# A change to a kernel

A Trainium2 kernel in raw Bass. Each change is traced through the code before it is run; then its result is given, and at the end why.

## The inputs

From the reference program:

~~~python
D_MODEL = 1024
BATCH = 1
SEQ = 256
DEPTH = 2
HEAD_DIM = 64
MOBA_HEADS = 8
DSA_HEADS = 8
MOBA_BLOCK = 256
MOBA_TOPK = 3
MOBA_QCHUNK = 32
DSA_TOPK = 256
DSA_QBLOCK = 128
IDX_HEADS = 4
IDX_DIM = 64
REL_BUCKETS = 32
REL_MAX_DIST = 1024
MLA_HEADS = 16
MLA_Q_RANK = 384
MLA_KV_RANK = 256
MLA_NOPE = 64
MLA_ROPE = 32
MLA_V = 64
MLA_QK = MLA_NOPE + MLA_ROPE
MLA_QBLOCK = 128
ROPE_BASE = 10000.0
D_FF_DENSE = 2816
N_EXPERTS = 8
TOP_K = 2
D_FF_EXPERT = 3584
EPS = 1e-6
EVEN_IN_SIZES = [MOBA_HEADS * HEAD_DIM] * 3 + [DSA_HEADS * HEAD_DIM] * 3 + [IDX_HEADS * IDX_DIM, IDX_DIM, IDX_HEADS]
D_IN_EVEN = sum(EVEN_IN_SIZES)
ODD_IN_SIZES = [MLA_Q_RANK, MLA_KV_RANK, MLA_ROPE]
D_IN_ODD = sum(ODD_IN_SIZES)
kernel_name = "hybrid_moba_dsa_mla_moe"
_drawn_inputs = setup_inputs
def setup_inputs(seed: int = 0) -> dict:
    key = jax.random.key(seed)
    ks = iter(jax.random.split(key, 40))
    f32 = jnp.float32
    def w(shape, fan_in):
        return jax.random.normal(next(ks), shape, f32) * (fan_in ** -0.5)
    def gain(shape):
        return 1.0 + 0.1 * jax.random.normal(next(ks), shape, f32)
    NE = (DEPTH + 1) // 2
    NO = DEPTH // 2
    return {
        "x": jax.random.normal(next(ks), (BATCH, SEQ, D_MODEL), f32),
        "rel_bias": 0.5 * jax.random.normal(next(ks), (REL_BUCKETS, MOBA_HEADS + DSA_HEADS), f32),
        "mix_norm_e": gain((NE, D_MODEL)),
        "w_in_e": w((NE, D_MODEL, D_IN_EVEN), D_MODEL),
        "moba_q_norm": gain((NE, HEAD_DIM)),
        "moba_k_norm": gain((NE, HEAD_DIM)),
        "dsa_q_norm": gain((NE, HEAD_DIM)),
        "dsa_k_norm": gain((NE, HEAD_DIM)),
        "w_out_e": w((NE, (MOBA_HEADS + DSA_HEADS) * HEAD_DIM, D_MODEL), (MOBA_HEADS + DSA_HEADS) * HEAD_DIM),
        "ffn_norm_e": gain((NE, D_MODEL)),
        "w_gate_e": w((NE, D_MODEL, D_FF_DENSE), D_MODEL),
        "w_up_e": w((NE, D_MODEL, D_FF_DENSE), D_MODEL),
        "w_down_e": w((NE, D_FF_DENSE, D_MODEL), D_FF_DENSE),
        "mix_norm_o": gain((NO, D_MODEL)),
        "w_in_o": w((NO, D_MODEL, D_IN_ODD), D_MODEL),
        "q_a_norm": gain((NO, MLA_Q_RANK)),
        "kv_a_norm": gain((NO, MLA_KV_RANK)),
        "w_uq": w((NO, MLA_Q_RANK, MLA_HEADS * MLA_QK), MLA_Q_RANK),
        "w_ukv": w((NO, MLA_KV_RANK, MLA_HEADS * (MLA_NOPE + MLA_V)), MLA_KV_RANK),
        "mla_q_norm": gain((NO, MLA_QK)),
        "mla_k_norm": gain((NO, MLA_QK)),
        "w_out_o": w((NO, MLA_HEADS * MLA_V, D_MODEL), MLA_HEADS * MLA_V),
        "ffn_norm_o": gain((NO, D_MODEL)),
        "w_router": w((NO, D_MODEL, N_EXPERTS), D_MODEL),
        "b_router": 0.01 * jax.random.normal(next(ks), (NO, N_EXPERTS), f32),
        "w_gate_o": w((NO, N_EXPERTS, D_MODEL, D_FF_EXPERT), D_MODEL),
        "w_up_o": w((NO, N_EXPERTS, D_MODEL, D_FF_EXPERT), D_MODEL),
        "w_down_o": w((NO, N_EXPERTS, D_FF_EXPERT, D_MODEL), D_FF_EXPERT),
    }
def setup_inputs(seed=0):
    import zlib
    import numpy as np
    out = dict(_drawn_inputs(seed))
    spreads = {}
    factors = {}
    for name, (base, spread) in spreads.items():
        noise = np.random.default_rng([zlib.crc32(name.encode()), seed]).standard_normal(out[name].shape)
        drawn = base * np.exp(spread * noise) if base else spread * noise
        out[name] = __import__('jax').numpy.asarray(drawn.astype(out[name].dtype))
    for name, factor in factors.items():
        out[name] = (out[name] * factor).astype(out[name].dtype)
    return out
~~~

## The kernel

This version passes the check below. Parts that the changes do not touch are left out, as marked.

~~~python
import concourse.bass as bass
from concourse import mybir
from contextlib import ExitStack
P = 128
S = 256
TT = S // P
D = 1024
DC = D // P
HD = 64
NH = 16
IDXH = 4
BUCKETS = 32
FFD = 2816
QR, KVR, ROPE = 384, 256, 32
QKD = 96
NE = 8
FFE = 3584
DSA_KEEP = 64
EPS = 1e-6
MASKED = -1e30
TAKEN = -3e38
K_ID, K_IOTA, K_TRI, K_ONES = 0, 128, 256, 384
# ... lines 23 to 28 left out
STG = 3
CW = 2048
NT = 512
G_MIX_E, G_FFN_E, G_MIX_O, G_FFN_O, G_QA, G_KVA, G_HEAD, G_MLA, G_ROWS = 0, 8, 16, 24, 32, 35, 37, 41, 43
IDXW = IDXH * HD + HD + IDXH
FF_TILES = -(-FFD // NT)
# ... lines 35 to 39 left out
def hybrid_trunk(nc, x, rel_bias, mix_norm_e, w_in_e, moba_q_norm, moba_k_norm, dsa_q_norm,
# ... lines 41 to 45 left out
    def rows(w, r0, k, c0, n):
        return w[0][r0:r0 + k * P, c0:c0 + n].rearrange("(k p) n -> p k n", p=P)
    chunks = []
    def plan(aps):
        first = len(chunks)
        chunks.extend(aps)
        return first
    IN_TILES = [(6 * NT, IDXW)] + [(n * NT, NT) for n in range(6)]
    IN_TURN = [0, 1, 2, None, 3, 4, None]
# ... lines 55 to 62 stand in the diff
    C_HEADS = plan([a for g in range(GROUPS) for a in
                    (rows(w_uq, 0, 3, g * GH * QKD, GH * QKD), rows(w_ukv, 0, 2, g * GH * P, GH * P))])
    C_OUTO = plan([rows(w_out_o, kh * 512, 4, n * NT, NT) for n in range(2) for kh in range(2)])
    C_ROUTE = plan([rows(w_router, 0, DC, 0, NE)])
    C_MOE = len(chunks)
    with ExitStack() as ctx:
        sems = {}
        def sem(name):
            if name not in sems:
                sems[name] = ctx.enter_context(nc.semaphore(name))
            return sems[name]
        def sb(name, shape, dt=f32):
            return ctx.enter_context(nc.sbuf_tensor(name, shape, dt))
# ... lines 76 to 78 left out
        X = sb("X", [P, TT, D])
        a_hi = sb("a_hi", [P, DC, S], f32r)
        a_lo = sb("a_lo", [P, DC, S], f32r)
        cst = sb("cst", [P, K_ALL])
# ... lines 83 to 89 stand in the diff
        pos = sb("pos", [P, TT, 2 * NE])
        comb = sb("comb", [P, TT, NE])
        need = sb("need", [1, NE + 1], i32)
        ident = cst[:, K_ID:K_ID + P]
# ... lines 94 to 98 left out
        def place(at, name, shape, dt=f32):
# ... lines 100 to 104 left out
        xn, z = place(0, "xn", [P, TT, D])
        v0, _ = place(0, "v0", [P, TT, NH * HD])
# ... lines 107 to 114 left out
        idxn, z1 = place(z, "idxn", [P, TT, 384])
# ... lines 116 to 122 left out
        grow, _ = place(z - 512, "grow", [G_ROWS, P])
# ... lines 124 to 126 left out
        sg, z = place(z, "sg", [P, TT, NT])
        hn, z = place(z, "hn", [P, 2, TT, NT])
# ... lines 129 to 136 left out
        kpe, z = place(z, "kpe", [P, TT, ROPE])
# ... lines 138 to 140 left out
        ffg, _ = place(z, "ffg", [P, D])
# ... lines 142 to 144 left out
        h_hi, z = place(z0, "h_hi", [P, TT, D], f32r)
        h_lo, z = place(z, "h_lo", [P, TT, D], f32r)
# ... lines 147 to 158 left out
        PS = ctx.enter_context(nc.psum_tensor("PS", [P, 8, NT], f32))
        bias_dram = nc.dram_tensor("bias_scratch", [16, LOG], f32)
        raw_full = [sem(f"raw_full{i}") for i in range(RAW)]
        hi_done, lo_done, mm_done = sem("hi_done"), sem("lo_done"), sem("mm_done")
        FB0 = [sum(w // 256 for w in FF_W[:j]) for j in range(FF_TILES + 1)]
        N_GAINS = 6 + 4
# ... lines 165 to 179 stand in the diff
                    sp.dma_start(bias_in[:, 0:LOG], buckets).then_inc(sem("buckets_in"), 16)
                    sp.dma_start(bias_in[0:BUCKETS, LOG:LOG + 16], rel_bias).then_inc(sem("buckets_in"), 16)
                if c >= RAW:
                    sp.wait_ge(lo_done, c - RAW + 1)
# ... lines 184 to 217 left out
        def _(act):
            nsplit = [0]
            def split(c):
# ... lines 221 to 223 left out
                if c >= STG:
                    act.wait_ge(mm_done, c - STG + 1)
                n = chunks[c].shape[1] * chunks[c].shape[2]
                nc.scalar.activation(w_hi[:, c % STG, 0:n], raw[:, c % RAW, 0:n], ACT.Copy).then_inc(hi_done, 1)
# ... lines 228 to 271 stand in the diff
                        h = h0 + s - 3
# ... lines 273 to 277 left out
                    if s < n:
                        h = h0 + s
                        act.wait_ge(sem("at_max"), h + 1)
                        nc.scalar.activation(logits[:, h % 4, 0:P], logits[:, h % 4, 0:P], ACT.Exp,
                                             bias=nm[:, h, 0:1], accum_out=rs[:, h, 0:1]).then_inc(sem("at_exp"), 1)
                        nc.scalar.activation(logits[:, h % 4, P:LOG], logits[:, h % 4, P:LOG], ACT.Exp,
                                             bias=nm[:, h, 1:2], accum_out=rs[:, h, 1:2]).then_inc(sem("at_exp"), 1)
                    if s >= 4 and (h0 + s - 4) % 2:
                        h = h0 + s - 4
# ... lines 287 to 293 stand in the diff
                    act.wait_ge(sem("qk_tr"), 2 * m + half + 1)
                    bank = 4 + 2 * (m % 2) + half
                    src = PS[:, bank, :].rearrange("p (d t) -> p d t", d=2)
# ... lines 297 to 307 left out
            for n in range(7):
# ... lines 309 to 316 left out
                    act.wait_ge(sem("qk_ms"), m)
# ... lines 318 to 320 left out
                if n == 2:
                    for h in range(IDXH):
                        act.wait_ge(sem("idx_mm"), h + 1)
                        if h >= 2:
                            act.wait_ge(sem("idx_acc"), 2 * (h - 1))
# ... lines 326 to 333 stand in the diff
                    nc.scalar.activation(act_hi[:, 2 * k:2 * k + 2, :],
                                         PS[:, 4 + k % 4, :].rearrange("p (d t) -> p d t", d=2), ACT.Copy)\
                        .then_inc(sem("ff_hi"), 1)
            for k in range(4 * FF_TILES + 4):
                split_to(max(nsplit[0], C_FF + k + 1))
# ... lines 339 to 352 stand in the diff
                    bank, off = ((4, 0), (4, S), (5, 0), (6, 0), (6, S))[d]
                    act.wait_ge(sem("lat_tr"), bank - 3)
                    nc.scalar.activation(lat_hi[:, d, :], PS[:, bank, off:off + S], ACT.Copy,
                                         scale=gain[:, G_QA + d:G_QA + d + 1]).then_inc(sem("lat_hi"), 1)
            act.wait_ge(mm_done, C_LAT + 2)
            for t in range(TT):
                nc.scalar.activation(sq1[:, t * QR:(t + 1) * QR], PS[:, t, 0:QR], ACT.Square,
                                     accum_out=st[:, 24 + t:25 + t]).then_inc(sem("lat_ss"), 1)
            act.wait_ge(sem("lat_ms"), 1)
            nc.scalar.activation(st[:, 34:36], st[:, 30:32], ACT.Sqrt).then_inc(sem("lat_rt"), 1)
# ... lines 363 to 372 stand in the diff
            lat_evac((3, 4))
            split_to(C_HEADS + 3)
# ... lines 375 to 380 left out
            for g in range(GROUPS):
# ... lines 382 to 400 left out
                split_to(C_HEADS + 2 * g + 5)
            group_evac(GROUPS - 2, 1)
# ... lines 403 to 410 stand in the diff
                act.wait_ge(mm_done, c - STG + 1 + i * EXPERT_CHUNKS)
                nc.scalar.activation(w_hi[:, c % STG, :], raw[:, c % RAW, :], ACT.Copy).then_inc(hi_done, 1)
# ... lines 413 to 480 left out
        def _(dve):
            steps = [0]
            def step(ins):
                steps[0] += 1
                ins.then_inc(sem("dve_step"), 1)
                dve.wait_ge(sem("dve_step"), steps[0])
# ... lines 487 to 494 left out
            def split_to(c):
                while nsplit[0] < c:
                    split(nsplit[0])
            def gains():
                dve.wait_ge(sem("gain_tr"), 1)
                nc.vector.tensor_copy(gain[:, 0:G_ROWS], PS[:, 0, 0:G_ROWS]).then_inc(sem("gain_copy"), 1)
                dve.wait_ge(sem("gain_copy"), 1)
                nc.vector.tensor_scalar(gain[:, G_ROWS:G_ROWS + 4], gain[:, G_HEAD:G_HEAD + 4], HD ** -0.5, None, ALU.mult)\
                    .then_inc(sem("gain_set"), 1)
# ... lines 504 to 547 stand in the diff
                        h = h0 + s
# ... lines 549 to 551 left out
                        bank = PS[:, 4 + h % 2, :]
                        for t, (a, b) in enumerate(((0, P), (P, LOG))):
                            out, top = logits[:, h % 4, a:b], nm[:, h, 2 + t:3 + t]
                            if bias and h >= 8:
                                ins = nc.vector.tensor_tensor(out, bank[:, a:b], brev[:, h, 0:b - a][:, ::-1], ALU.add)
# ... lines 557 to 575 left out
                    if s >= 5 and (h0 + s - 5) % 2:
                        h = h0 + s - 5
                        dve.wait_ge(sem("at_ohi"), h // 2 + 1)
                        nc.vector.tensor_tensor(a_lo[:, h // 2 % 8, :], PS[:, h // 2 % 2, 0:S], a_hi[:, h // 2 % 8, :],
# ... lines 580 to 586 stand in the diff
                    nc.vector.max(top8[:, 0:8], score[:, 0:P])
                    step(nc.vector.max(top8[:, 8:16], score[:, P:LOG]))
                    nc.vector.match_replace(score[:, 0:P], top8[:, 0:8], score[:, 0:P], TAKEN)
                    step(nc.vector.match_replace(score[:, P:LOG], top8[:, 8:16], score[:, P:LOG], TAKEN))
            for n in range(7):
                split_to(min(C_IN + 2 * n + 4, C_OUTE + 1))
                dve.wait_ge(mm_done, C_IN + 2 * n + 2)
                pair = PS[:, 2 * (n % 2):2 * (n % 2) + 2, :]
                m = IN_TURN[n]
                if m:
                    dve.wait_ge(sem("sq_set"), m)
# ... lines 598 to 605 stand in the diff
                        dve.wait_ge(sem("qk_tr"), 2 * (m - 1))
                    nc.vector.tensor_tensor(qn[:, m % 2, :, :].rearrange("p t (h d) -> p t h d", d=HD),
                                            pair.rearrange("p t (h d) -> p t h d", d=HD),
# ... lines 609 to 622 stand in the diff
                    dve.wait_ge(sem("cst_in"), 16)
# ... lines 624 to 638 left out
            heads(0, NH, lg, True)
# ... lines 640 to 654 stand in the diff
                    nc.vector.tensor_tensor(act_lo[:, 2 * k:2 * k + 2, :],
                                            PS[:, 4 + k % 4, :].rearrange("p (d t) -> p d t", d=2),
                                            act_hi[:, 2 * k:2 * k + 2, :], ALU.subtract).then_inc(sem("ff_lo"), 1)
            for k in range(4 * FF_TILES + 4):
                split_to(max(nsplit[0], C_FF + k + 1))
                if k % 4 == 1 and k >= 5:
                    j = (k - 5) // 4
                    w = FF_W[j]
                    dve.wait_ge(sem("gate_read"), j + 1)
# ... lines 664 to 671 stand in the diff
            dve.wait_ge(sem("down_half"), 1)
            residual(0, PS[:, 0:2, :])
# ... lines 674 to 680 stand in the diff
                    bank, off = ((4, 0), (4, S), (5, 0), (6, 0), (6, S))[d]
                    dve.wait_ge(sem("lat_hi"), (2, 2, 3, 5, 5)[d])
                    nc.vector.scalar_tensor_tensor(out=lat_lo[:, d, :], in0=PS[:, bank, off:off + S],
                                                   scalar=gain[:, G_QA + d:G_QA + d + 1],
# ... lines 685 to 691 stand in the diff
                ins = nc.vector.tensor_scalar(latn[:, t, 0:QR], PS[:, t, 0:QR], st[:, 44 + t:45 + t], None, ALU.mult)
            ins.then_inc(sem("lat_n"), 1)
# ... lines 694 to 704 stand in the diff
            split_to(C_HEADS + 3)
            dve.wait_ge(sem("gbc_in"), 32)
            for b, at in enumerate((K_COS, K_SIN)):
                for s in range(2):
                    tab = cst[:, at:at + TT * 16].rearrange("p (t n) -> p t n", t=TT)
                    ins = nc.vector.tensor_tensor(rtab[:, s, b, :, :].rearrange("p t (a n) -> p t a n", a=2),
# ... lines 711 to 719 left out
            for g in range(GROUPS):
# ... lines 721 to 755 left out
                for b in range(2):
                    ins = nc.vector.tensor_tensor(r2[b], xq, rtab[:, 0, b, :, :].unsqueeze(2).to_broadcast([P, TT, GH, ROPE]),
# ... lines 758 to 760 left out
                nc.vector.tensor_tensor(xq[:, :, :, 16:32], r2[0][:, :, :, 16:32], r2[1][:, :, :, 0:16], ALU.add)\
# ... lines 762 to 777 stand in the diff
            nc.vector.tensor_reduce(st[:, 40:42], R(0), AX.X, ALU.max)
# ... lines 779 to 782 left out
            step(nc.vector.tensor_tensor(F(1), F(1), F(2), ALU.add))
# ... lines 784 to 789 stand in the diff
            step(nc.vector.tensor_tensor(R(7), R(7), R(6), ALU.mult))
# ... lines 791 to 920 left out
            pool.wait_ge(sem("resid"), 4)
# ... lines 922 to 926 left out
            pool.wait_ge(sem("hnat_lo"), 2)
# ... lines 928 to 931 left out
        def _(pe):
            def product(dst, xh, xl, wh, wl, first, last):
                nc.tensor.matmul(dst, xh, wh, start=first, stop=False)
                nc.tensor.matmul(dst, xh, wl, start=False, stop=False)
                return nc.tensor.matmul(dst, xl, wh, start=False, stop=last)
            def chunk(c, kn, n, body):
                pe.wait_ge(lo_done, c + 1)
# ... lines 939 to 969 stand in the diff
# ... lines 970 to 986 left out
                    if s >= 4:
# ... lines 988 to 993 left out
# ... lines 994 to 1003 stand in the diff
                if m >= 2:
                    pe.wait_ge(sem("qk_evac"), 2 * (m - 1))
                for half in range(2):
                    bank = 4 + 2 * (m % 2) + half
# ... lines 1008 to 1015 left out
                    pe.wait_ge(sem("tile_read"), n + 1)
# ... lines 1017 to 1019 left out
                    pe.wait_ge(sem("tile_read"), n - 1)
# ... lines 1021 to 1041 left out
            pe.wait_ge(sem("tile_read"), 7)
            pe.wait_ge(sem("qk_evac"), 10)
            def r0(h):
                return HD * (h % 2)
            heads(0, NH, lambda h, t: qT0[r0(h):r0(h) + HD, h // 2, t * P:(t + 1) * P],
# ... lines 1047 to 1055 stand in the diff
                    if k >= 4:
                        pe.wait_ge(sem("ff_lo"), k - 3)
                    for d in range(2):
                        for t in range(TT):
                            f = (2 * (k - FB0[j]) + d) * P
# ... lines 1061 to 1072 stand in the diff
            for q in range(FFD // 256):
                pe.wait_ge(sem("ff_lo"), q + 1)
                def body(hi, lo):
                    for half in range(2):
                        cols = slice(half * NT, (half + 1) * NT)
                        for t in range(TT):
                            for k in range(2):
                                f = 2 * q + k
                                xs = [a[:, f, t * P:(t + 1) * P] for a in (act_hi, act_lo)]
                                ins = product(PS[:, 2 * half + t, :], *xs, hi[:, k, cols], lo[:, k, cols],
                                              f == 0, f == FFD // P - 1)
                        if half == 0 and q == FFD // 256 - 1:
                            ins.then_inc(sem("down_half"), 1)
                    return ins
# ... lines 1087 to 1095 stand in the diff
                    for t in range(TT):
# ... lines 1097 to 1135 left out
            heads(NH, NH, lambda h, t: qkT[0:QKD, h - NH, t * P:(t + 1) * P],
# ... lines 1137 to 1145 stand in the diff
            sel = [rt[:, 6, t * NE:(t + 1) * NE] for t in range(TT)]
# ... lines 1147 to 1151 left out
            pe.wait_ge(sem("hnat_lo"), 2)
# ... lines 1153 to 1204 left out
                    def body(hi, lo):
                        for kk in range(4):
                            dc = 4 * kh + kk
                            ins = product(PS[:, 2 * w + j % 2, :], a_hi[:, dc, 0:P], a_lo[:, dc, 0:P],
                                          hi[:, kk, :], lo[:, kk, :], dc == 0, dc == DC - 1)
                        return ins
# ... lines 1211 to 1223 left out
                    def body(hi, lo):
                        for kk in range(2):
                            f = 2 * q + kk
                            for half in range(2):
                                cols = slice(half * NT, (half + 1) * NT)
                                ins = product(PS[:, 2 + half, :], e_hi[:, f, :], e_lo[:, f, :],
                                              hi[:, kk, cols], lo[:, kk, cols], f == 0, f == FFE // P - 1)
                        return ins
# ... lines 1232 to 1278 left out
    half = ROPE // 2
# ... lines 1280 to 1300 left out
    consts, buckets = shape_constants()
# ... lines 1302 to 1310 left out
~~~

## The check

Each version is built for the chip and then run in the instruction-level simulator with its race detector on. The run must end, and the outputs must be finite and agree with the reference within bounds. A version can fail by a data race, a semaphore race, a deadlock, NaN or inf, wrong values, a read of memory that it has not written, or a refusal by the build. The simulator fills memory that was never written with NaN and refuses most reads of bytes that still belong to an earlier tile.

## Change 1, to the kernel above

~~~diff
--- before.py
+++ after.py
@@ -55,8 +55,8 @@
     C_IN = plan([rows(w_in_e, kh * 512, 4, c, n) for c, n in IN_TILES for kh in range(2)])
     C_OUTE = plan([rows(w_out_e, kh * 512, 4, n * NT, NT) for n in range(2) for kh in range(2)])
     FF_W = [min(NT, FFD - j * NT) for j in range(FF_TILES)]
-    C_FF = plan([rows(w, kh * 512, 4, j * NT, FF_W[j]) for j in range(FF_TILES)
-                 for w in (w_gate_e, w_up_e) for kh in range(2)])
+    C_FF = plan([rows((w_gate_e, w_up_e)[u], kh * 512, 4, j * NT, FF_W[j]) for j in range(FF_TILES)
+                 for u, kh in (((0, 0), (0, 1), (1, 0), (1, 1)) if j else ((0, 0), (1, 0), (0, 1), (1, 1)))])
     C_FD = plan([rows(w_down_e, q * 256, 2, 0, D) for q in range(FFD // 256)])
     LAT = [(0, QR), (QR, KVR + ROPE)]
     C_LAT = plan([rows(w_in_o, kh * 512, 4, c, n) for c, n in LAT for kh in range(2)])
@@ -83,7 +83,7 @@
         gain = sb("gain", [P, G_ROWS + 5])
         gate_bias = sb("gate_bias", [P, NE])
         st = sb("st", [P, 96])
-        nst = sb("nst", [P, 4, 13])
+        nst = sb("nst", [P, 4, 15])
         nm = sb("nm", [P, 2 * NH, 4])
         top8 = sb("top8", [P, 16])
         rs = sb("rs", [P, 2 * NH, 4])
@@ -165,15 +165,10 @@
         block = ctx.enter_context(nc.Block())
         @block.sync
         def _(sp):
-            sp.dma_start(X[:, :, :], x[0].rearrange("(t p) d -> p t d", p=P)).then_inc(sem("x_in"), 16)
-            sp.dma_start(ident, consts[:, K_ID:K_ID + P]).then_inc(sem("id_in"), 16)
-            for r0, src in ((G_MIX_E, mix_norm_e), (G_FFN_E, ffn_norm_e), (G_MIX_O, mix_norm_o),
-                            (G_FFN_O, ffn_norm_o), (G_QA, q_a_norm), (G_KVA, kv_a_norm)):
-                n = src.shape[1] // P
-                sp.dma_start(grow[r0:r0 + n, :], src[0].rearrange("(r p) -> r p", p=P)).then_inc(sem("gains_in"), 16)
-            for m, src in enumerate((moba_q_norm, moba_k_norm, dsa_q_norm, dsa_k_norm)):
-                sp.dma_start(grow[G_HEAD + m:G_HEAD + m + 1, :].rearrange("r (a n) -> r a n", a=2),
-                             src.unsqueeze(1).to_broadcast([1, 2, HD])).then_inc(sem("gains_in"), 16)
+            for half in range(2):
+                cols = slice(half * NT, (half + 1) * NT)
+                sp.dma_start(X[:, :, cols], x[0].rearrange("(t p) d -> p t d", p=P)[:, :, cols])\
+                    .then_inc(sem(f"x_in{half}"), 16)
             for c, src in enumerate(chunks):
                 if c == 2:
                     sp.dma_start(cst[:, P:K_ALL], consts[:, P:K_ALL]).then_inc(sem("cst_in"), 16)
@@ -228,44 +223,27 @@
             def split_to(c):
                 while nsplit[0] < c:
                     split(nsplit[0])
-            def norm(q):
-                if q == 0:
-                    act.wait_ge(sem("spare_set"), 1)
-                nc.scalar.activation(nst[:, q, 12:13], nst[:, q, 12:13], ACT.Sqrt)
-                if q == 0:
-                    act.wait_ge(sem("x_in"), 16)
-                for half in range(2):
-                    cols = slice(half * NT, (half + 1) * NT)
-                    if q:
-                        act.wait_ge(sem("resid"), 2 * (q - 1) + half + 1)
-                    for t in range(TT):
-                        nc.scalar.activation(xn[:, t, cols], X[:, t, cols], ACT.Square,
-                                             accum_out=nst[:, q, 2 * half + t:2 * half + t + 1]).then_inc(sem("norm_ss"), 1)
-                act.wait_ge(sem("norm_ms"), q + 1)
-                nc.scalar.activation(nst[:, q, 8:10], nst[:, q, 6:8], ACT.Sqrt).then_inc(sem("norm_rt"), 1)
-                if q < 3:
-                    act.wait_ge(sem("norm_rc"), q + 1)
-                    for half in range(2):
-                        cols = slice(half * NT, (half + 1) * NT)
-                        nc.scalar.activation(xn[:, 1, cols], X[:, 1, cols], ACT.Copy, scale=nst[:, q, 11:12])\
-                            .then_inc(sem("norm_xn1"), 1)
-                if q == 0:
-                    act.wait_ge(sem("gain_set"), 1)
-                for c in range(4):
+            def norm_evac(q, half):
+                for c in (2 * half, 2 * half + 1):
                     act.wait_ge(sem("norm_t"), 4 * q + c + 1)
-                    if q == 3:
-                        nc.scalar.activation(a_hi[:, 2 * c:2 * c + 2, :],
-                                             PS[:, 4 + c, :].rearrange("p (d t) -> p d t", d=2), ACT.Copy)\
-                            .then_inc(sem("norm_hi"), 2)
-                        continue
                     for d in range(2):
                         dc = 2 * c + d
                         nc.scalar.activation(a_hi[:, dc, :], PS[:, 4 + c, d * S:(d + 1) * S], ACT.Copy,
                                              scale=gain[:, 8 * q + dc:8 * q + dc + 1]).then_inc(sem("norm_hi"), 1)
-                if q == 3:
-                    act.wait_ge(sem("hn_set"), 4)
-                    for t in range(TT):
-                        nc.scalar.activation(h_hi[:, t, :], xn[:, t, :], ACT.Copy).then_inc(sem("hnat_hi"), 1)
+            def norm_squares(q, half):
+                if q:
+                    act.wait_ge(sem("resid"), 2 * (q - 1) + half + 1)
+                else:
+                    act.wait_ge(sem(f"x_in{half}"), 16)
+                cols = slice(half * NT, (half + 1) * NT)
+                for t in range(TT):
+                    nc.scalar.activation(xn[:, t, cols], X[:, t, cols], ACT.Square,
+                                         accum_out=nst[:, q, 2 * half + t:2 * half + t + 1]).then_inc(sem("norm_ss"), 1)
+            def norm_root(q):
+                act.wait_ge(sem("norm_ms"), q + 1)
+                nc.scalar.activation(nst[:, q, 8:10], nst[:, q, 6:8], ACT.Sqrt).then_inc(sem("norm_rt"), 1)
+            def spare_root(q):
+                nc.scalar.activation(nst[:, q, 12:13], nst[:, q, 12:13], ACT.Sqrt)
             def heads(h0, n, logits, probs_t):
                 for s in range(n + 4):
                     if 3 <= s <= n + 2:
@@ -287,7 +265,24 @@
                         act.wait_ge(sem("at_pv"), h + 1)
                         nc.scalar.activation(a_hi[:, h // 2 % 8, :], PS[:, h // 2 % 2, 0:S], ACT.Copy)\
                             .then_inc(sem("at_ohi"), 1)
-            norm(0)
+            act.dma_start(ident, consts[:, K_ID:K_ID + P]).then_inc(sem("id_in"), 16)
+            for r0, src in ((G_MIX_E, mix_norm_e), (G_FFN_E, ffn_norm_e), (G_MIX_O, mix_norm_o),
+                            (G_FFN_O, ffn_norm_o), (G_QA, q_a_norm), (G_KVA, kv_a_norm)):
+                n = src.shape[1] // P
+                act.dma_start(grow[r0:r0 + n, :], src[0].rearrange("(r p) -> r p", p=P)).then_inc(sem("gains_in"), 16)
+            for m, src in enumerate((moba_q_norm, moba_k_norm, dsa_q_norm, dsa_k_norm)):
+                act.dma_start(grow[G_HEAD + m:G_HEAD + m + 1, :].rearrange("r (a n) -> r a n", a=2),
+                              src.unsqueeze(1).to_broadcast([1, 2, HD])).then_inc(sem("gains_in"), 16)
+            act.wait_ge(sem("spare_set"), 1)
+            spare_root(0)
+            norm_squares(0, 0)
+            act.wait_ge(sem("gain_set"), 1)
+            norm_evac(0, 0)
+            split_to(1)
+            norm_evac(0, 1)
+            split_to(2)
+            norm_squares(0, 1)
+            norm_root(0)
             split_to(STG)
             def qk_evac(m):
                 for half in range(2):
@@ -326,8 +321,14 @@
                         nc.scalar.activation(relu[:, h % 2, :], PS[:, 4 + h % 2, 0:LOG], ACT.Relu).then_inc(sem("idx_relu"), 1)
             split_to(C_OUTE + STG)
             heads(0, NH, lg, pT)
+            spare_root(1)
+            split_to(C_FF + 1)
+            norm_evac(1, 0)
+            norm_squares(1, 0)
             split_to(C_FF + 2)
-            norm(1)
+            norm_evac(1, 1)
+            norm_squares(1, 1)
+            norm_root(1)
             def ff_evac(j):
                 for k in range(FB0[j], FB0[j + 1]):
                     act.wait_ge(sem("ff_tr"), k + 1)
@@ -339,14 +340,24 @@
                 if k % 4 == 3 and k // 4 < FF_TILES:
                     j = k // 4
                     w = FF_W[j]
-                    act.wait_ge(mm_done, C_FF + 4 * j + 2)
+                    act.wait_ge(mm_done, C_FF + 4 * j + (2 if j else 3))
                     if j >= 1:
                         act.wait_ge(sem("up_read"), j)
-                    nc.scalar.activation(sg[:, :, 0:w], PS[:, 0:2, 0:w], ACT.Silu).then_inc(sem("gate_read"), 1)
+                    else:
+                        act.wait_ge(sem("norm_rc"), 2)
+                    for t in range(TT):
+                        ins = nc.scalar.activation(sg[:, t, 0:w], PS[:, t, 0:w], ACT.Silu, scale=nst[:, 1, 10 + t:11 + t])
+                    ins.then_inc(sem("gate_read"), 1)
                 if k % 4 == 3 and k >= 7:
                     ff_evac((k - 7) // 4)
             split_to(C_LAT + 2)
-            norm(2)
+            spare_root(2)
+            norm_evac(2, 0)
+            norm_squares(2, 0)
+            split_to(C_LAT + 3)
+            norm_evac(2, 1)
+            norm_squares(2, 1)
+            norm_root(2)
             split_to(C_LAT + 4)
             def lat_evac(ds):
                 for d in ds:
@@ -363,10 +374,12 @@
             split_to(C_HEADS + 2)
             lat_evac((0, 1, 2))
             act.wait_ge(mm_done, C_LAT + 4)
+            act.wait_ge(sem("norm_rc"), 3)
             for t in range(TT):
                 nc.scalar.activation(sq1[:, TT * QR + t * KVR:TT * QR + (t + 1) * KVR], PS[:, 2 + t, 0:KVR], ACT.Square,
                                      accum_out=st[:, 26 + t:27 + t]).then_inc(sem("lat_ss"), 1)
                 nc.scalar.activation(kpj[:, t * ROPE:(t + 1) * ROPE], PS[:, 2 + t, KVR:KVR + ROPE], ACT.Square,
+                                     scale=nst[:, 2, 10 + t:11 + t],
                                      accum_out=st[:, 28 + t:29 + t]).then_inc(sem("lat_ss"), 1)
             act.wait_ge(sem("lat_ms"), 2)
             nc.scalar.activation(st[:, 36:38], st[:, 32:34], ACT.Sqrt).then_inc(sem("lat_rt"), 1)
@@ -403,8 +416,16 @@
             group_evac(GROUPS - 1, 0)
             group_evac(GROUPS - 1, 1)
             heads(NH, NH, lg1, pT1)
+            spare_root(3)
             split_to(C_MOE)
-            norm(3)
+            norm_evac(3, 0)
+            norm_squares(3, 0)
+            norm_evac(3, 1)
+            norm_squares(3, 1)
+            norm_root(3)
+            act.wait_ge(sem("hn_set"), 4)
+            for t in range(TT):
+                nc.scalar.activation(h_hi[:, t, :], xn[:, t, :], ACT.Copy).then_inc(sem("hnat_hi"), 1)
             def esplit(i, k):
                 c = C_MOE + k
                 act.wait_ge(raw_full[c % RAW], 16 * (c // RAW + 1) + i * (16 * EXPERT_CHUNKS // RAW))
@@ -504,44 +525,31 @@
                 dve.wait_ge(sem("gain_set"), 1)
                 step(nc.vector.memset(gain[64:P, G_MLA:G_MLA + 2], 1.0))
                 step(nc.vector.tensor_scalar(gain[:, G_ROWS + 4:G_ROWS + 5], gain[:, G_MLA:G_MLA + 1], QKD ** -0.5, None, ALU.mult))
-            def norm(q):
-                dve.wait_ge(sem("norm_ss"), 4 * q + 2)
-                step(nc.vector.tensor_scalar(nst[:, q, 4:6], nst[:, q, 0:2], 1.0 / D, EPS, ALU.mult, ALU.add))
-                dve.wait_ge(sem("norm_ss"), 4 * q + 4)
-                nc.vector.scalar_tensor_tensor(out=nst[:, q, 6:8], in0=nst[:, q, 2:4], scalar=1.0 / D, in1=nst[:, q, 4:6],
-                                               op0=ALU.mult, op1=ALU.add).then_inc(sem("norm_ms"), 1)
-                dve.wait_ge(sem("norm_rt"), q + 1)
-                nc.vector.reciprocal(nst[:, q, 10:12], nst[:, q, 8:10]).then_inc(sem("norm_rc"), 1)
-                dve.wait_ge(sem("norm_rc"), q + 1)
-                for half in range(2):
-                    cols = slice(half * NT, (half + 1) * NT)
-                    if q < 3:
-                        nc.vector.tensor_scalar(xn[:, 0, cols], X[:, 0, cols], nst[:, q, 10:11], None, ALU.mult)\
-                            .then_inc(sem("norm_xn0"), 1)
-                        continue
-                    for t in range(TT):
-                        nc.vector.scalar_tensor_tensor(out=xn[:, t, cols], in0=X[:, t, cols], scalar=nst[:, q, 10 + t:11 + t],
-                                                       in1=ffg[:, cols], op0=ALU.mult, op1=ALU.mult).then_inc(sem("hn_set"), 1)
-                if q == 0:
-                    gains()
-                for c in range(4):
+            def norm_split(q, half):
+                for c in (2 * half, 2 * half + 1):
                     dve.wait_ge(sem("norm_hi"), 8 * q + 2 * c + 2)
-                    if q == 3:
-                        nc.vector.tensor_tensor(a_lo[:, 2 * c:2 * c + 2, :],
-                                                PS[:, 4 + c, :].rearrange("p (d t) -> p d t", d=2),
-                                                a_hi[:, 2 * c:2 * c + 2, :], ALU.subtract).then_inc(sem("norm_lo"), 2)
-                        continue
                     for d in range(2):
                         dc = 2 * c + d
                         nc.vector.scalar_tensor_tensor(out=a_lo[:, dc, :], in0=PS[:, 4 + c, d * S:(d + 1) * S],
                                                        scalar=gain[:, 8 * q + dc:8 * q + dc + 1],
                                                        in1=a_hi[:, dc, :].bitcast(f32), op0=ALU.mult,
                                                        op1=ALU.subtract).then_inc(sem("norm_lo"), 1)
-                if q == 3:
-                    for t in range(TT):
-                        dve.wait_ge(sem("hnat_hi"), t + 1)
-                        nc.vector.tensor_tensor(h_lo[:, t, :], xn[:, t, :], h_hi[:, t, :], ALU.subtract)\
-                            .then_inc(sem("hnat_lo"), 1)
+            def norm_scale(q):
+                dve.wait_ge(sem("norm_ss"), 4 * q + 2)
+                step(nc.vector.tensor_scalar(nst[:, q, 4:6], nst[:, q, 0:2], 1.0 / D, EPS, ALU.mult, ALU.add))
+                dve.wait_ge(sem("norm_ss"), 4 * q + 4)
+                nc.vector.scalar_tensor_tensor(out=nst[:, q, 6:8], in0=nst[:, q, 2:4], scalar=1.0 / D, in1=nst[:, q, 4:6],
+                                               op0=ALU.mult, op1=ALU.add).then_inc(sem("norm_ms"), 1)
+                dve.wait_ge(sem("norm_ms"), q + 1)
+                step(nc.vector.tensor_scalar(nst[:, q, 13:15], nst[:, q, 6:8], EPS, None, ALU.mult))
+                dve.wait_ge(sem("norm_rt"), q + 1)
+                nc.vector.reciprocal(nst[:, q, 10:12], nst[:, q, 8:10]).then_inc(sem("norm_rc"), 1)
+                dve.wait_ge(sem("norm_rc"), q + 1)
+            def token_scale(q, shape):
+                r = nst[:, q, 10:12]
+                while len(r.shape) < len(shape):
+                    r = r.unsqueeze(len(r.shape))
+                return r.to_broadcast(shape)
             def heads(h0, n, logits, bias):
                 for s in range(n + 5):
                     if s < n:
@@ -580,7 +588,12 @@
                                                 ALU.subtract).then_inc(sem("at_olo"), 1)
             nc.vector.memset(bias_in[BUCKETS:BUCKETS + 1, LOG:LOG + 16], 1.0).then_inc(sem("ones_set"), 1)
             nc.vector.memset(nst[:, :, 12:13], 1.0).then_inc(sem("spare_set"), 1)
-            norm(0)
+            gains()
+            norm_split(0, 0)
+            split_to(1)
+            norm_split(0, 1)
+            split_to(2)
+            norm_scale(0)
             split_to(STG)
             def top_rounds(r0, r1):
                 for r in range(r0, r1):
@@ -598,8 +611,10 @@
                     nc.vector.tensor_reduce(st[:, 80:96], sq[:, :, :].rearrange("p t (h d) -> p (t h) d", d=HD), AX.X, ALU.add)\
                         .then_inc(sem("sq_read"), 1)
                     dve.wait_ge(sem("sq_read"), m)
-                    nc.vector.tensor_scalar(st[:, 48:64], st[:, 80:96], 1.0 / HD, EPS, ALU.mult, ALU.add)\
-                        .then_inc(sem("qk_ms"), 1)
+                    nc.vector.scalar_tensor_tensor(out=st[:, 48:64].rearrange("p (t h) -> p t h", t=TT),
+                                                   in0=st[:, 80:96].rearrange("p (t h) -> p t h", t=TT), scalar=1.0 / HD,
+                                                   in1=nst[:, 0, 13:15].unsqueeze(2).to_broadcast([P, TT, 8]),
+                                                   op0=ALU.mult, op1=ALU.add).then_inc(sem("qk_ms"), 1)
                     dve.wait_ge(sem("qk_rt"), m)
                     step(nc.vector.reciprocal(st[:, 48:64], st[:, 64:80]))
                     if m >= 3:
@@ -609,14 +624,14 @@
                                             st[:, 48:64].rearrange("p (t h) -> p t h", t=TT).unsqueeze(3).to_broadcast([P, TT, 8, HD]),
                                             ALU.mult).then_inc(sem("tile_read"), 1)
                 elif n:
-                    if n == 3:
-                        dve.wait_ge(sem("norm_t"), 4)
-                    nc.vector.tensor_copy(v0[:, :, (n // 6) * NT:(n // 6 + 1) * NT], pair).then_inc(sem("tile_read"), 1)
+                    nc.vector.tensor_tensor(v0[:, :, (n // 6) * NT:(n // 6 + 1) * NT], pair, token_scale(0, [P, TT, NT]),
+                                            ALU.mult).then_inc(sem("tile_read"), 1)
                 else:
-                    nc.vector.tensor_copy(idxn[:, :, 0:320], pair[:, :, 0:320])
-                    nc.vector.tensor_copy(idxn[:, :, 320:384], pair[:, :, 256:320])
-                    nc.vector.tensor_scalar(st[:, 16:24].rearrange("p (t h) -> p t h", t=TT), pair[:, :, 320:324],
-                                            HD ** -0.5 * IDXH ** -0.5, None, ALU.mult).then_inc(sem("tile_read"), 1)
+                    nc.vector.tensor_tensor(idxn[:, :, 0:320], pair[:, :, 0:320], token_scale(0, [P, TT, 320]), ALU.mult)
+                    nc.vector.tensor_tensor(idxn[:, :, 320:384], pair[:, :, 256:320], token_scale(0, [P, TT, HD]), ALU.mult)
+                    nc.vector.scalar_tensor_tensor(out=st[:, 16:24].rearrange("p (t h) -> p t h", t=TT), in0=pair[:, :, 320:324],
+                                                   scalar=HD ** -0.5 * IDXH ** -0.5, in1=token_scale(0, [P, TT, IDXH]),
+                                                   op0=ALU.mult, op1=ALU.mult).then_inc(sem("tile_read"), 1)
                     dve.wait_ge(sem("brow_mm"), 1)
                     nc.vector.tensor_copy(brow[:, :], PS[0:16, 7, 0:LOG]).then_inc(sem("brow_set"), 1)
                 if n == 2:
@@ -640,15 +655,19 @@
             def residual(n, result):
                 half = X[:, :, n * NT:(n + 1) * NT]
                 nc.vector.tensor_tensor(half, half, result, ALU.add).then_inc(sem("resid"), 1)
-            def residuals(c_out, c_next):
-                split_to(c_out + 4)
+            def residuals(q, c_out):
+                split_to(c_out + 3)
                 dve.wait_ge(mm_done, c_out + 2)
                 residual(0, PS[:, 0:2, :])
-                split_to(c_next)
+                split_to(c_out + 5)
+                norm_split(q, 0)
+                if q == 1:
+                    split_to(c_out + 6)
                 dve.wait_ge(mm_done, c_out + 4)
                 residual(1, PS[:, 2:4, :])
-            residuals(C_OUTE, C_FF + 2)
-            norm(1)
+                norm_split(q, 1)
+                norm_scale(q)
+            residuals(1, C_OUTE)
             def ff_evac(j):
                 for k in range(FB0[j], FB0[j + 1]):
                     dve.wait_ge(sem("ff_hi"), k + 1)
@@ -664,8 +683,11 @@
                     dve.wait_ge(mm_done, C_FF + 4 * j + 4)
                     if j >= 2:
                         dve.wait_ge(sem("ff_tr"), FB0[j - 1])
-                    nc.vector.tensor_tensor(hn[:, j % 2, :, 0:w], PS[:, 2:4, 0:w], sg[:, :, 0:w], ALU.mult)\
-                        .then_inc(sem("up_read"), 1)
+                    for t in range(TT):
+                        ins = nc.vector.scalar_tensor_tensor(out=hn[:, j % 2, t, 0:w], in0=PS[:, 2 + t, 0:w],
+                                                             scalar=nst[:, 1, 10 + t:11 + t], in1=sg[:, t, 0:w],
+                                                             op0=ALU.mult, op1=ALU.mult)
+                    ins.then_inc(sem("up_read"), 1)
                 if k % 4 == 3 and k >= 7:
                     ff_evac((k - 7) // 4)
             split_to(C_LAT + 1)
@@ -674,7 +696,10 @@
             split_to(C_LAT + 2)
             dve.wait_ge(mm_done, C_LAT)
             residual(1, PS[:, 2:4, :])
-            norm(2)
+            norm_split(2, 0)
+            split_to(C_LAT + 3)
+            norm_split(2, 1)
+            norm_scale(2)
             split_to(C_LAT + 4)
             def lat_split(ds):
                 for d in ds:
@@ -685,7 +710,8 @@
                                                    in1=lat_hi[:, d, :].bitcast(f32), op0=ALU.mult, op1=ALU.subtract)\
                         .then_inc(sem("lat_lo"), 1)
             dve.wait_ge(sem("lat_ss"), 2)
-            nc.vector.tensor_scalar(st[:, 30:32], st[:, 24:26], 1.0 / QR, EPS, ALU.mult, ALU.add).then_inc(sem("lat_ms"), 1)
+            nc.vector.scalar_tensor_tensor(out=st[:, 30:32], in0=st[:, 24:26], scalar=1.0 / QR, in1=nst[:, 2, 13:15],
+                                           op0=ALU.mult, op1=ALU.add).then_inc(sem("lat_ms"), 1)
             dve.wait_ge(sem("lat_rt"), 1)
             step(nc.vector.reciprocal(st[:, 44:46], st[:, 34:36]))
             for t in range(TT):
@@ -694,11 +720,12 @@
             split_to(C_HEADS + 2)
             lat_split((0, 1, 2))
             dve.wait_ge(sem("lat_ss"), 6)
-            nc.vector.tensor_scalar(st[:, 32:34], st[:, 26:28], 1.0 / KVR, EPS, ALU.mult, ALU.add).then_inc(sem("lat_ms"), 1)
+            nc.vector.scalar_tensor_tensor(out=st[:, 32:34], in0=st[:, 26:28], scalar=1.0 / KVR, in1=nst[:, 2, 13:15],
+                                           op0=ALU.mult, op1=ALU.add).then_inc(sem("lat_ms"), 1)
             dve.wait_ge(sem("lat_rt"), 2)
             step(nc.vector.reciprocal(st[:, 46:48], st[:, 36:38]))
             for t in range(TT):
-                nc.vector.tensor_copy(kpe[:, t, :], PS[:, 2 + t, KVR:KVR + ROPE])
+                nc.vector.tensor_scalar(kpe[:, t, :], PS[:, 2 + t, KVR:KVR + ROPE], nst[:, 2, 10 + t:11 + t], None, ALU.mult)
                 ins = nc.vector.tensor_scalar(latn[:, t, QR:QR + KVR], PS[:, 2 + t, 0:KVR], st[:, 46 + t:47 + t], None, ALU.mult)
             ins.then_inc(sem("lat_n"), 1)
             lat_split((3, 4))
@@ -762,16 +789,22 @@
                     .then_inc(sem("grp_qk"), 1)
                 split_to(C_HEADS + 2 * g + 5)
             heads(NH, NH, lg1, False)
-            residuals(C_OUTO, C_MOE)
+            residuals(3, C_OUTO)
             dve.wait_ge(sem("ffg_in"), 16)
-            norm(3)
+            for t in range(TT):
+                for half in range(2):
+                    cols = slice(half * NT, (half + 1) * NT)
+                    nc.vector.scalar_tensor_tensor(out=xn[:, t, cols], in0=X[:, t, cols], scalar=nst[:, 3, 10 + t:11 + t],
+                                                   in1=ffg[:, cols], op0=ALU.mult, op1=ALU.mult).then_inc(sem("hn_set"), 1)
             dve.wait_ge(sem("bias8_in"), 16)
             dve.wait_ge(mm_done, C_ROUTE + 1)
             R = lambda k: rt[:, k, 0:TT * NE].rearrange("p (t e) -> p t e", t=TT)
             F = lambda k: rt[:, k, :].rearrange("p (t e f) -> p t e f", t=TT, e=NE)
             wide = [P, TT, NE, NE]
-            step(nc.vector.tensor_tensor(R(0), PS[:, 0:2, 0:NE],
-                                         gate_bias[:, :].unsqueeze(1).to_broadcast([P, TT, NE]), ALU.add))
+            for t in range(TT):
+                ins = nc.vector.scalar_tensor_tensor(out=R(0)[:, t, :], in0=PS[:, t, 0:NE], scalar=nst[:, 3, 10 + t:11 + t],
+                                                     in1=gate_bias[:, :], op0=ALU.mult, op1=ALU.add)
+            step(ins)
             other, own = R(0).unsqueeze(2).to_broadcast(wide), R(0).unsqueeze(3).to_broadcast(wide)
             low = cst[:, K_LOW:K_LOW + NE * NE].rearrange("p (e f) -> p e f", e=NE).unsqueeze(1).to_broadcast(wide)
             nc.vector.tensor_tensor(F(1), other, own, ALU.is_gt)
@@ -784,6 +817,9 @@
             step(nc.vector.tensor_reduce(R(5), F(1), AX.X, ALU.add))
             nc.vector.tensor_scalar(R(6), R(5), 1.5, None, ALU.is_lt).then_inc(sem("sel_set"), 1)
             dve.wait_ge(sem("sel_set"), 1)
+            for t in range(TT):
+                dve.wait_ge(sem("hnat_hi"), t + 1)
+                nc.vector.tensor_tensor(h_lo[:, t, :], xn[:, t, :], h_hi[:, t, :], ALU.subtract).then_inc(sem("hnat_lo"), 1)
             FAR = 1000.0
             dve.wait_ge(sem("place_mm"), 1)
             step(nc.vector.tensor_scalar(R(7), PS[:, 4:6, 0:NE], FAR, None, ALU.add))
@@ -939,31 +975,31 @@
                 hi = w_hi[:, c % STG, 0:kn * n].rearrange("p (k n) -> p k n", k=kn)
                 lo = w_lo[:, c % STG, 0:kn * n].rearrange("p (k n) -> p k n", k=kn)
                 body(hi, lo).then_inc(mm_done, 1)
+            def part(c, first, last, k0, kn, n, bank, xh=a_hi, xl=a_lo, norm=None):
+                def body(hi, lo):
+                    for t in range(TT):
+                        for k in range(kn):
+                            kk = k0 + k
+                            if norm is not None and t == 0:
+                                pe.wait_ge(sem("norm_lo"), 8 * norm + kk + 1)
+                            ins = product(PS[:, bank + t, 0:n], xh[:, kk, t * P:(t + 1) * P], xl[:, kk, t * P:(t + 1) * P],
+                                          hi[:, k, :], lo[:, k, :], first and k == 0, last and k == kn - 1)
+                    return ins
+                chunk(c, kn, n, body)
             def project(c0, nchunks, kn, n, bank, xh=a_hi, xl=a_lo, x0=0, norm=None):
                 for q in range(nchunks):
-                    def body(hi, lo):
-                        for t in range(TT):
-                            for k in range(kn):
-                                kk = x0 + q * kn + k
-                                if norm is not None and t == 0:
-                                    pe.wait_ge(sem("norm_lo"), 8 * norm + kk + 1)
-                                ins = product(PS[:, bank + t, 0:n], xh[:, kk, t * P:(t + 1) * P], xl[:, kk, t * P:(t + 1) * P],
-                                              hi[:, k, :], lo[:, k, :], q == 0 and k == 0, q == nchunks - 1 and k == kn - 1)
-                        return ins
-                    chunk(c0 + q, kn, n, body)
-            def norm(q):
-                for c in range(4):
-                    if c % 2 == 0:
-                        if q < 3:
-                            pe.wait_ge(sem("norm_xn0"), 2 * q + c // 2 + 1)
-                            pe.wait_ge(sem("norm_xn1"), 2 * q + c // 2 + 1)
-                        else:
-                            pe.wait_ge(sem("hn_set"), c + 2)
+                    part(c0 + q, q == 0, q == nchunks - 1, x0 + q * kn, kn, n, bank, xh, xl, norm)
+            def norm_turn(q, half):
+                if q:
+                    pe.wait_ge(sem("resid"), 2 * (q - 1) + half + 1)
+                else:
+                    pe.wait_ge(sem(f"x_in{half}"), 16)
+                for c in (2 * half, 2 * half + 1):
                     for d in range(2):
                         for t in range(TT):
                             dc = 2 * c + d
                             ins = nc.tensor.transpose(PS[:, 4 + c, d * S + t * P:d * S + (t + 1) * P],
-                                                      xn[:, t, dc * P:(dc + 1) * P], ident)
+                                                      X[:, t, dc * P:(dc + 1) * P], ident)
                     ins.then_inc(sem("norm_t"), 1)
             def heads(h0, n, q_of, k_of, v_of, probs_t):
                 for s in range(n + 4):
@@ -994,10 +1030,11 @@
                         nc.tensor.matmul(dst[:, P:S], v_of(h, 1), probs_t[:, h % 2, S:LOG], start=False, stop=True)\
                             .then_inc(sem("at_pv"), 1)
             pe.wait_ge(sem("id_in"), 16)
+            norm_turn(0, 0)
+            norm_turn(0, 1)
             pe.wait_ge(sem("gains_in"), 16 * N_GAINS)
             pe.wait_ge(sem("mla_in"), 32)
             nc.tensor.transpose(PS[:, 0, 0:G_ROWS], grow[:, :], cst[0:G_ROWS, K_ID:K_ID + G_ROWS]).then_inc(sem("gain_tr"), 1)
-            norm(0)
             def turn_heads(m):
                 if m == 2:
                     pe.wait_ge(sem("idx_relu"), IDXH)
@@ -1047,9 +1084,10 @@
                   lambda h: kT0[r0(h):r0(h) + HD, h // 2, :],
                   lambda h, t: v0[:, t, h * HD:(h + 1) * HD], pT)
             pe.wait_ge(sem("at_olo"), NH // 2)
-            for n in range(2):
-                project(C_OUTE + 2 * n, 2, 4, NT, 2 * n)
-            norm(1)
+            project(C_OUTE, 2, 4, NT, 0)
+            part(C_OUTE + 2, True, False, 0, 4, NT, 2)
+            norm_turn(1, 0)
+            part(C_OUTE + 3, False, True, 4, 4, NT, 2)
             def turn_ff(j):
                 pe.wait_ge(sem("up_read"), j + 1)
                 for k in range(FB0[j], FB0[j + 1]):
@@ -1061,12 +1099,15 @@
                             ins = nc.tensor.transpose(PS[:, 4 + k % 4, d * S + t * P:d * S + (t + 1) * P],
                                                       hn[:, j % 2, t, f:f + P], ident)
                     ins.then_inc(sem("ff_tr"), 1)
-            for j in range(FF_TILES):
-                if j:
-                    pe.wait_ge(sem("gate_read"), j)
-                project(C_FF + 4 * j, 2, 4, FF_W[j], 0, norm=None if j else 1)
-                if j:
-                    turn_ff(j - 1)
+            part(C_FF, True, False, 0, 4, FF_W[0], 0, norm=1)
+            norm_turn(1, 1)
+            part(C_FF + 1, True, False, 0, 4, FF_W[0], 2)
+            part(C_FF + 2, False, True, 4, 4, FF_W[0], 0, norm=1)
+            part(C_FF + 3, False, True, 4, 4, FF_W[0], 2)
+            for j in range(1, FF_TILES):
+                pe.wait_ge(sem("gate_read"), j)
+                project(C_FF + 4 * j, 2, 4, FF_W[j], 0)
+                turn_ff(j - 1)
                 project(C_FF + 4 * j + 2, 2, 4, FF_W[j], 2)
             pe.wait_ge(sem("gate_read"), FF_TILES)
             pe.wait_ge(sem("up_read"), FF_TILES)
@@ -1087,9 +1128,11 @@
                 chunk(C_FD + q, 2, D, body)
                 if q == 1:
                     turn_ff(FF_TILES - 1)
-            norm(2)
-            for n in range(2):
-                project(C_LAT + 2 * n, 2, 4, LAT[n][1], 2 * n, norm=None if n else 2)
+            norm_turn(2, 0)
+            part(C_LAT, True, False, 0, 4, LAT[0][1], 0, norm=2)
+            norm_turn(2, 1)
+            part(C_LAT + 1, False, True, 4, 4, LAT[0][1], 0, norm=2)
+            project(C_LAT + 2, 2, 4, LAT[1][1], 2)
             def turn_lat(ds):
                 for d in ds:
                     bank, off = ((4, 0), (4, S), (5, 0), (6, 0), (6, S))[d]
@@ -1137,9 +1180,11 @@
                   lambda h: qkT[0:QKD, h - NH, S:2 * S],
                   lambda h, t: v1[:, t, (h - NH) * 64:(h - NH + 1) * 64], pT1)
             pe.wait_ge(sem("at_olo"), NH)
-            for n in range(2):
-                project(C_OUTO + 2 * n, 2, 4, NT, 2 * n)
-            norm(3)
+            project(C_OUTO, 2, 4, NT, 0)
+            part(C_OUTO + 2, True, False, 0, 4, NT, 2)
+            norm_turn(3, 0)
+            part(C_OUTO + 3, False, True, 4, 4, NT, 2)
+            norm_turn(3, 1)
             project(C_ROUTE, 1, DC, NE, 0, norm=3)
             pe.wait_ge(sem("sel_set"), 1)
             tri, ones = cst[:, K_TRI:K_TRI + P], cst[:, K_ONES:K_ONES + P]
~~~

### Trace

1. Hunks in order.
- `C_FF`: tile 0 planned as gate0, up0, gate1, up1; other tiles unchanged.
- `nst` grows from 13 to 15 columns, 32 bytes per partition.
- SP: X loads as two halves on `x_in0`/`x_in1`; ident and gain loads move to the ACT queue.
- ACT: `norm` becomes `norm_evac`, `norm_squares`, `norm_root`, `spare_root`; Silu and the kpe square take a token scale.
- DVE: `norm_split`, `norm_scale`, `token_scale`; scaling moves to v0, idxn, st 16:24, the up product, kpe and the router. EPS terms come from `nst` 13:15. The `norm_t` wait at n == 3 goes. `h_lo` moves after `sel_set`.
- PE: `part`, `norm_turn` on X (banks 4 to 7), and interleaved orders for OUTE, FF tile 0, LAT and OUTO.

2. Is the algebra right? `a_hi` now holds gain times X transposed, so each product lacks r = 1/sqrt(ms+EPS). For q and k heads, `st[:, 80:96]/HD + nst[:, 0, 13:15]` has 13:15 = EPS*(ms+EPS) = EPS/r². The root therefore normalises the unscaled head exactly as before. The same holds for both latent norms with `nst[:, 2, 13:15]`. v0, idxn and the index weights get r; gate gets r inside Silu and up gets r outside; kpe gets r, as does its Square sum. The router computes PS*r + bias, and the gain used is row 24 = `G_FFN_O`. The experts take `xn` = X*r*ffg through `h_hi`. No printed projection is missed.

3. Are the statistics ordered? Squares give `nst` 0:2 then 2:4, with `norm_ss` at 4q+2 and 4q+4. 6:8 increments `norm_ms`, which DVE waits for before writing 13:15 under `step`. 10:12 is followed by `dve.wait_ge(sem("norm_rc"), q + 1)`. ACT's readers of 10:12 wait `norm_rc` 2 before tile 0's Silu and 3 before the kpj Square. The memset of column 12 is covered by `spare_set`. Closed.

4. Start-up. PE waits `id_in`, transposes on x_in0 then x_in1, then transposes `grow` into bank 0. DVE runs `gains()`, giving `gain_set`; ACT then evacuates banks 4,5 (`norm_hi` 1..4), splits chunk 0 and evacuates 6,7. DVE takes `norm_split(0,0)` at `norm_hi` 2,4, then `split_to(1)`, in matching order. Then `norm_ss` 4, `norm_ms` 1, `norm_rt` 1. No cycle. Bank 0 is reused by the first projection only after `norm_lo` 1, which follows DVE's gain copy. Ten gain DMAs share `gains_in`, and the wait is for the full 160.

5. Does removing the `norm_t` wait expose v0, which aliases `xn`? PE now transposes X, so no PE read of `xn` remains there. ACT's junk squares in `xn` are complete at `norm_ss` 4, which DVE passed in `norm_scale(0)` before v0. Closed.

6. OUTE, with C_FF = C_OUTE+4. PE: chunks +0, +1 into banks 0,1; +2 into banks 2,3 with a_hi 0..3; `norm_turn(1,0)` waits `resid` 1; +3 reads a_hi 4..7. DVE: `split_to(c_out+3)`, mm_done +2, residual 0, `split_to(c_out+5)`, `norm_split(1,0)`. ACT: `split_to(C_FF+1)` needs mm_done up to C_OUTE+2, which is met without ACT. Chunk +3 needs lo_done +4, which the DVE split supplies. ACT then writes a_hi 0..3 while +3 may run. Do any old readers remain? Chunk +2 read 0..3, but it stands before the transposes that raise `norm_t` 5; the Trainium skill's TensorE page says MATMULs complete in program order. Chunk +3 reads only 4..7. a_lo follows through `norm_hi`. Closed.

7. FF tile 0. `part(C_FF)` needs lo_done C_FF+1 (given) and `norm_lo` 9..12 (given by `norm_split(1,0)`); banks 0,1 were released by `resid` 1. `norm_turn(1,1)` waits `resid` 2. DVE first needs `split_to(c_out+6)`: chunk C_OUTE+5 on ACT needs mm_done C_OUTE+3, and ACT reaches it before `norm_evac(1,1)`. Then mm_done +4 is met by chunk +3. So `resid` 2 arrives and ACT writes a_hi 4..7 only after `norm_t` 7, behind chunk +3. `part(C_FF+1)` into banks 2,3 is behind `resid` 2.

8. Chunk C_FF+2 needs DVE's loop split at k = 2, after `norm_scale(1)`. That needs `norm_ss` 8 from ACT's squares, which need only `resid` 2. No cycle. C_FF+2 closes the gate, and ACT waits mm_done C_FF+3: the `(2 if j else 3)` agrees with the plan. Up closes at C_FF+4, DVE's wait. Gate and up groups stay open together but in banks 0,1 and 2,3, so neither start clears the other. Each bank starts once, at `first and k == 0`.

9. Gate tile j = 1: PE waits `gate_read` 1 before bank 0. The increment is on the t = 1 Silu only; ACT is a strict FIFO by the Trainium skill's ScalarE queue description, though that alone states no completion order. PE's write is also behind lo_done splits at C_FF+5, and DVE's hi_done C_FF+5 comes from a later ACT instruction, so t = 0 has one more ACT instruction after it; still order rests on in-order retirement. The Trainium skill gives per-instruction pipelining on ACT with no reordering, so overtaking by a same-length op is not indicated. The same applies to DVE's up product, where a DRAIN follows each op. The last tile, j = 5, has width 256 and the same waits. Small residual risk.

10. Transposes in `turn_ff(0)` reuse banks 4 and 5: `norm_lo` 16 was waited for in C_FF+2. Closed.

11. LAT. PE waited `ff_lo` 11, so banks 4..7 are free. `norm_turn(2,0)` waits `resid` 3, C_LAT waits `norm_lo` 17..20, then `norm_turn(2,1)` waits `resid` 4. DVE runs residual 1, `norm_split(2,0)`, `split_to(C_LAT+3)`; ACT splits C_LAT+2 after `norm_squares(2,0)`, needing mm_done C_LAT. It then evacuates half 1. Banks 2,3 are written by C_LAT+2 after `resid` 4. Closed.

12. OUTO. DVE's `split_to(c_out+5)` and ACT's `split_to(C_MOE)` need mm_done C_OUTO+2 at most. C_OUTO+3 lies after `norm_turn(3,0)`, which needs `resid` 5. The route waits `norm_lo` 25..32, and banks 0,1 were released by `resid` 5. `norm_hi`/`norm_lo` used to rise by 2 per pair at q = 3, now 1 per chunk twice: the totals 32 agree.

13. `hn_set` counts 4, then `h_hi`, `hnat_hi`. DVE raises `sel_set`, then writes `h_lo` before waiting `place_mm`; PE does `place_mm` after `sel_set` and waits `hnat_lo` 2 later. ACT needs nothing from PE there. No cycle. Banks 4,5 were drained by `norm_lo` 32.

14. Operands: broadcasts of `nst` have unit rank steps, and each DVE op takes one PSUM tensor and one SBUF tensor. The matrix-transposed X is fp32 like `xn`. DMA on ACT is a normal queue. Whether an omitted line waits on `x_in` or `norm_xn0` is not printed.

15. No fault was found. The riskiest new access is the overwrite of a_hi 0..3 while C_OUTE+3 is running, closed by `k0=4` and by `norm_t` 5 standing behind C_OUTE+2. The forecast is a pass.

Verdict before the run: it passes the check (chance of passing: 86 in 100).

### Result

The version passed the check. It also gave the right result on a Trainium2 chip.

## Why change 1 passed

A near version failed with a data race:

~~~text
PsumBankConflict: PSUM bank conflict (core 0): DVE READ(PS) and the earlier Activation READ(PS) both use PSUM bank 4, partitions 0-31, and nothing orders them: the earlier instruction is Activation instruction #16 and engine DVE is only synchronized with Activation instructions through #15.
Prior Instruction I-874 : ACT Activation out=[dt.float32r@a_hi_set+256:[[2048, 128], [1, 256]]] in=[dt.float32@PS_set+2304:[[4096, 128], [1, 256]], 0, dt.float32@gain_set+1:[[48, 128], [1, 1]], 0] func=ActivationFunctionType.Copy  update:S[norm_hi]++1
[cut]
~~~

From that version to this one:

~~~diff
--- before.py
+++ after.py
@@ -528,7 +528,7 @@
             def norm_split(q, half):
                 for c in (2 * half, 2 * half + 1):
+                    dve.wait_ge(sem("norm_hi"), 8 * q + 2 * c + 2)
                     for d in range(2):
                         dc = 2 * c + d
-                        dve.wait_ge(sem("norm_hi"), 8 * q + dc + 1)
                         nc.vector.scalar_tensor_tensor(out=a_lo[:, dc, :], in0=PS[:, 4 + c, d * S:(d + 1) * S],
                                                        scalar=gain[:, 8 * q + dc:8 * q + dc + 1],
~~~

The riskiest place is the shared PSUM bank in the evacuation. `norm_evac` reads each bank `4 + c` twice on ACT, once per `d`, raising `norm_hi` by 1 each time. `norm_split` reads the same bank twice on DVE. In this version `dve.wait_ge(sem("norm_hi"), 8 * q + 2 * c + 2)` stands before the `d` loop, so both ACT reads are complete before DVE's first. For q = 0, c = 0 it waits for 2.

The near version waited inside the loop for `8 * q + dc + 1`. For dc = 0 that is 1, enough for `a_hi` but not for the bank. The message's ACT instruction I-874 reads PS at 2304 = 4·512 + 256, with gain+1 and a_hi+256: bank 4, d = 1, dc = 1. It is ACT #16, while DVE is synchronized only through #15. The DVE side is not printed by id; likely it is the dc = 0 read.

The deciding rule is in the message and in the Trainium skill's PSUM page: two engines may not use one bank × quadrant at once, read against read included, even at disjoint columns. That page measured ScalarE-read with VectorE-read collisions on trn2; the near version on a chip is not run.

Elsewhere `part(C_OUTE + 3, False, True, 4, 4, NT, 2)` reads only `a_hi` 4 to 7 while ACT rewrites 0 to 3.

The trace in hindsight. Steps 6 to 8 and 11 to 12 carried the pass by tracing the new interleaving. Step 4 had the right counts, "`norm_split(0,0)` at `norm_hi` 2,4", but no step asked whether ACT and DVE could read one bank together, the risk the near version shows.

Step 8 says the squares "need only `resid` 2": they also stand behind `norm_evac(1, 1)`, which waits for `norm_t` 7 and 8; PE supplies both after `resid` 2, so there is still no cycle. Step 14 says "each DVE op takes one PSUM tensor and one SBUF tensor": the moved `h_lo` subtract and the `xn` scaling take SBUF tensors only.

Step 9 rested on assumed in-order completion; step 14 left omitted waits open. The clean run reports no fault in either.

To carry over. When one engine evacuates a PSUM bank in pieces and another reads the same bank, check that the second engine's first read waits for the first engine's last piece, not only for the SBUF piece that it consumes.
